# A change to a kernel

A Trainium2 kernel in raw Bass. Each change is traced through the code before it is run; then its result is given, and at the end why.

## The inputs

From the reference program:

~~~python
D_MODEL = 1024
BATCH = 1
SEQ = 128
DEPTH = 2
DEC_BATCH = 1
DEC_SEQ = 512
PAST_LEN = 256
GRID_W = 64
EPS = 1e-6
ROPE_THETA = 10000.0
BLOCK = 128
N_BRANCH = 3
A_HEADS = 8
A_NOPE = 64
A_ROPE = 32
A_QK = A_NOPE + A_ROPE
A_V = 64
Q_LORA = 384
KV_LORA = 256
B_GROUPS = 8
B_WIDTH = 512
B_CHUNK = 128
C_HEADS = 8
C_KV_HEADS = 2
C_GROUP = C_HEADS // C_KV_HEADS
C_HEAD_DIM = 64
WINDOW = 128
P_HEADS = 8
N_KEYS = 128
N_EXPERTS = N_KEYS * N_KEYS
P_QDIM = 256
P_TOPK = 16
TOKEN_BLOCK = 128
IN_SIZES = (Q_LORA, KV_LORA, A_ROPE, 2 * B_WIDTH, C_HEADS * C_HEAD_DIM,
            C_KV_HEADS * C_HEAD_DIM, C_KV_HEADS * C_HEAD_DIM, N_BRANCH * D_MODEL)
IN_DIM = sum(IN_SIZES)
IN_OFFSETS = tuple(sum(IN_SIZES[:i + 1]) for i in range(len(IN_SIZES) - 1))
kernel_name = 'hybrid_diffusion_prefix_trunk_step'
~~~

The reference program's inputs, by name, type and shape:

~~~text
x_prompt: float32 [1, 128, 1024]
x_sample: float32 [1, 512, 1024]
c: float32 [1, 1024]
cache_mla_ckv: float32 [1, 2, 256, 256]
cache_mla_krope: float32 [1, 2, 256, 32]
cache_swa_k: float32 [1, 2, 256, 2, 64]
cache_swa_v: float32 [1, 2, 256, 2, 64]
c_ctx: float32 [1024]
w_mod: float32 [2, 1024, 6144]
b_mod: float32 [2, 6144]
g_attn_norm: float32 [2, 1024]
w_in: float32 [2, 1024, 5536]
g_q_lora: float32 [2, 384]
w_uq: float32 [2, 384, 768]
g_kv_lora: float32 [2, 256]
w_ukv: float32 [2, 256, 1024]
g_qk_a_q: float32 [2, 96]
g_qk_a_k: float32 [2, 96]
w_o_a: float32 [2, 512, 1024]
g_v_b: float32 [2, 512]
w_s_b: float32 [2, 8, 128, 128]
b_s_b: float32 [2, 8, 128]
w_o_b: float32 [2, 512, 1024]
g_qk_c_q: float32 [2, 64]
g_qk_c_k: float32 [2, 64]
sink_c: float32 [2, 8]
w_o_c: float32 [2, 512, 1024]
w_out: float32 [2, 1024, 1024]
g_ffn_norm: float32 [2, 1024]
w_pq: float32 [2, 1024, 2048]
peer_keys: float32 [2, 8, 2, 128, 128]
peer_u: float32 [2, 16384, 1024]
peer_v: float32 [2, 16384, 1024]
~~~

## The kernel

This version passes the check below. Parts that the changes do not touch are left out, as marked.

~~~python
from contextlib import ExitStack
import concourse.bass as bass
from concourse import mybir
ALU = mybir.AluOpType
ACT = mybir.ActivationFunctionType
AX = mybir.AxisListType
F32 = mybir.dt.float32
U32 = mybir.dt.uint32
P = 128
D = 1024
L = 2
NT = 5
NKT = NT + 2
DK = D // P
EPS = 1e-6
H = 8
NOPE, ROPE, AQK = 64, 32, 96
QL, KVL = 384, 256
CD, CKV = 64, 2
TOPK = 16
NEXP = 128 * 128
SLOTS = H * TOPK
NEG = -1e30
LOW = -3.0e38
GAINS = {}
# ... lines 26 to 29 left out
NG = _at
UNIT = 2048
NU = 5
UNITS = ([(("mod", b, k), 2048) for b in range(12) for k in range(2)]
# ... lines 34 to 45 left out
UNO = {}
# ... lines 47 to 50 left out
WTOTAL = _at
# ... lines 52 to 88 left out
STEPS = tensor_steps()
ONE = ("mod", "kv", "cq", "ukv", "u", "uq", "v", "vm", "qc", "kc", "g", "p", "o")
TWO = ("hT", "ckvT", "kaT", "cqT", "kcT", "qT", "s", "PT", "oT", "mT", "pq")
ONES = [s for s in STEPS if s[0] in ONE]
PAIRS = [s for s in STEPS if s[0] in TWO]
ONE_NO = {s: j for j, s in enumerate(ONES)}
PAIR_NO = {s: j for j, s in enumerate(PAIRS)}
NB1, NB2 = 2, 3
LAST_USE = {}
# ... lines 98 to 103 left out
NORMS = ([(("n", 0), NT, D)] + [(("ckv", i), 1, KVL) for i in range(NT)] + [(("cq", i), 1, QL) for i in range(NT)]
# ... lines 105 to 107 left out
NORM_AT = {}
# ... lines 109 to 112 left out
NSTAT = _at
def a_keys(i):
    return [0] if i == 0 else list(range(1, NKT))
def c_keys(i):
    return [0] if i == 0 else [NT, NT + 1] + [t for t in (i - 1, i, i + 1) if 1 <= t < NT]
def unit_keys(u):
    i, r = divmod(u, 2 * H)
    return a_keys(i) if r < H else c_keys(i)
RING = 8
GRP = 4
BODY = 32
TURNS = SLOTS // BODY
NGRP = BODY // GRP
class Signal:
    def __init__(self, sem, layer):
        self.sem, self.layer = sem, layer
    def at(self, l, n):
        return l * self.layer + n
def build(nc, ins, outs):
    with ExitStack() as ctx:
        sb = lambda n, s, d=F32: ctx.enter_context(nc.sbuf_tensor(n, s, d))
        def signal(name, layer):
            return Signal(ctx.enter_context(nc.semaphore(name)), layer)
# ... lines 136 to 138 left out
        big = sb("big", [P, 7168 + 3584])
# ... lines 140 to 153 left out
        base = sb("base", [P, 1])
# ... lines 155 to 158 left out
        scr = lambda a, n: arena[:, S0 + a:S0 + a + n]
# ... lines 160 to 174 left out
        kaT = big[0:AQK, 0:7168].rearrange("p (h t) -> p h t", h=H)
        va = big[:, 7168:].rearrange("p (t n) -> p t n", t=NKT)
        merged = big[:, 0:NT * D].rearrange("p (t n) -> p t n", t=NT)
        g1 = big[:, 5120:7168].rearrange("p (s n) -> p s n", s=2)
        rows = big[:, 0:4096].rearrange("p (s a n) -> p s a n", s=2, a=2)
        grow = big[:, 4096:5120]
        pqT = big[:, 0:16 * NT * P].rearrange("p (q t) -> p q t", q=16)
        kcT = kcv[0:CD, 0:1792].rearrange("p (g t) -> p g t", g=CKV)
        vc = kcv[:, 1792:2688].rearrange("p (t n) -> p t n", t=NKT)
        g2 = kcv[:, 0:2048].rearrange("p (s n) -> p s n", s=2)
        modrow = z[0:2, :, :].rearrange("p t n -> p (t n)")[:, 0:6144]
        zflat = z[:, :, :].rearrange("p t n -> p (t n)")
        h2 = zflat[:, 0:NT * D].rearrange("p (t n) -> p t n", t=NT)
        keys = zflat[:, 5120:7168].rearrange("p (q n) -> p q n", q=16)
        oT = [z[:, i, 0:1536].rearrange("p (k t) -> p k t", k=12) for i in range(NT)]
        ring = [arena[:, r * 2 * D:(r + 1) * 2 * D] for r in range(RING)]
        T0 = RING * 2 * D - S0
        cand = scr(T0, 2048)
        v16 = scr(T0 + 2048, 256)
        i16 = scr(T0 + 2304, 256).bitcast(U32)
        i16f = scr(T0 + 2560, 256)
        tmpk = [zflat[:, 7168 + 256 * r:7168 + 256 * (r + 1)] for r in range(2)]
        cv = zflat[:, 7680:7808]
        ci = zflat[:, 7808:7936].bitcast(U32)
        cab = zflat[:, 7936:8192].bitcast(U32)
        cabf = zflat[:, 8192:8448]
        sel = zflat[:, 8448:8704]
        esum = zflat[:, 8704:8712]
        iota = zflat[:, 8712:8728]
        idx = [scr(T0 + 2816 + 128 * r, 128).bitcast(U32) for r in range(2)]
        gate = [scr(T0 + 3072 + 128 * r, 128) for r in range(2)]
        ihead = scr(T0 + 3328, BODY).bitcast(U32)
        ghead = scr(T0 + 3360, BODY)
        dots = scr(T0 + 3392, BODY)
        gel = scr(T0 + 3424, BODY)
        wts = scr(T0 + 3456, BODY)
        diag = [scr(T0 + 3488 + P * r, P) for r in range(RING)]
        assert T0 + 3488 + RING * P <= 6240
        ps = ctx.enter_context(nc.psum_tensor("ps", [P, 8, 512], F32))
        one = [ps[:, b, :] for b in range(NB1)]
        pair = [ps[:, 2 + 2 * b:4 + 2 * b, :].rearrange("p a n -> p (a n)") for b in range(NB2)]
        acc = [ps[:, 0:2, :].rearrange("p a n -> p (a n)"), pair[2]]
        modd = nc.dram_tensor("mod_rows", [2, 6144], F32, kind="Internal").ap()
        def uses(n, total, b):
            return (total - b + n - 1) // n
# ... lines 220 to 230 left out
        pair_free = [signal(f"pair_free{b}", uses(NB2, len(PAIRS), b)) for b in range(NB2)]
# ... lines 232 to 235 left out
        keys_in = signal("keys_in", 16)
# ... lines 237 to 269 left out
        oT_ready = signal("oT_ready", 2 * NT)
        sg_ready = signal("sg_ready", 6 * NT)
        merge_done = signal("merge_done", 6 * NT)
        mT_ready = signal("mT_ready", NT)
        pq_ready = signal("pq_ready", 16)
        scores_full = signal("scores_full", 2 * NT)
        scores_used = signal("scores_used", 2 * NT)
        cv_ready = signal("cv_ready", NT)
        ce_ready = signal("ce_ready", NT)
        idx_ready = signal("idx_ready", NT)
        head_ready = signal("head_ready", NT * TURNS)
        g_land = [signal(f"g_land{r}", 16 * NT * SLOTS // RING) for r in range(RING)]
        dots_ready = signal("dots_ready", NT * SLOTS // GRP)
        gel_ready = signal("gel_ready", NT * SLOTS // GRP)
        wts_ready = signal("wts_ready", NT * SLOTS // GRP)
        diag_ready = signal("diag_ready", NT * SLOTS)
        slot_used = signal("slot_used", NT * SLOTS + RING)
# ... lines 287 to 289 left out
        waits_passed = signal("waits_passed", 0)
        def alone(eng):
            eng.sem_inc(waits_passed.sem, 1)
        def unit_ap(l, n):
            _, at, size = UNO[n]
            row = ins["weights"][bass.ds(l, 1), at:at + P * size]
            return row.rearrange("a (p n) -> (a p) n", p=P)
        def unit_in(name, k, shape):
            i, _, size = UNO[name]
            return wring[i % NU][:, 0:size].rearrange("p (k n) -> p k n", k=shape)
        def one_of(step):
            return one[ONE_NO[step] % NB1]
        def pair_of(step):
            return pair[PAIR_NO[step] % NB2]
# ... lines 304 to 328 left out
        def _(pool):
            nc.gpsimd.memset(zeros[:], 0.0)
            nc.gpsimd.memset(mhalf[:], -0.5)
            nc.gpsimd.memset(ones[:], 1.0)
            nc.gpsimd.memset(base[:], 0.0).then_inc(const_ready.sem, 1)
            pool.wait_ge(const_ready.sem, 1)
            alone(pool)
            with pool.Fori(0, L) as l:
                for e, (key, cols, width) in enumerate(NORMS):
                    _, at, _, _ = NORM_AT[key]
                    pool.wait_ge(ss_ready.sem, ss_ready.at(l, e + 1))
                    alone(pool)
                    nc.gpsimd.tensor_scalar(ss[:, at:at + cols], ss[:, at:at + cols], 1.0 / width, EPS,
                                            ALU.mult, ALU.add).then_inc(mid_ready.sem, 1)
                    pool.wait_ge(mid_ready.sem, mid_ready.at(l, e + 1))
                    alone(pool)
                    nc.gpsimd.tensor_tensor(rstd[:, at:at + cols], ss[:, at:at + cols],
                                            mhalf[:].to_broadcast([P, cols]), ALU.pow).then_inc(rstd_ready.sem, 1)
                pool.wait_ge(pair_full.sem, pair_full.at(l, len(PAIRS)))
                alone(pool)
                for i in range(NT):
                    with pool.Fori(0, TURNS) as t:
                        pool.wait_ge(head_ready.sem, l * head_ready.layer + t + (i * TURNS + 1))
                        alone(pool)
                        for s in range(BODY):
                            pool.wait_ge(slot_used.sem, l * slot_used.layer + t * BODY + (i * SLOTS + s + 1))
                            alone(pool)
                            pool.indirect_dma_start(
                                out=ring[s % RING], out_offset=None, in_=ins["experts"],
                                in_offset=bass.IndirectOffsetOnAxis(ap=ihead[:, s:s + 1], axis=0)
                            ).then_inc(g_land[s % RING].sem, 16)
                pool.drain().then_inc(layer_end.sem, 1)
                pool.wait_ge(layer_end.sem, layer_end.at(l, 5))
                alone(pool)
        @block.tensor
        def _(pe):
            MM = nc.tensor.matmul
            TR = nc.tensor.transpose
# ... lines 367 to 369 left out
            with pe.Fori(0, L) as l:
                landed = set()
                def unit(name, k):
                    n = UNO[name][0]
                    if name not in landed:
                        landed.add(name)
                        pe.wait_ge(w_land[n % NU].sem, w_land[n % NU].at(l, 16 * (n // NU + 1)))
                    return unit_in(name, 0, k)
                def project(dst, i, name, cols):
                    for k in range(DK):
                        w = unit((name[0], name[1], k // 4), 4)
                        last = MM(dst[:, 0:cols], hT[:, k, i * P:(i + 1) * P], w[:, k % 4, :], start=k == 0, stop=k == DK - 1)
                    return last
                for step in STEPS:
# ... lines 384 to 389 left out
                    elif step in PAIR_NO:
                        j = PAIR_NO[step]
                        if j >= NB2:
                            pe.wait_ge(pair_free[j % NB2].sem, pair_free[j % NB2].at(l, j // NB2))
                        dst = pair_of(step)
                    if kind == "mod":
# ... lines 396 to 525 left out
                    elif kind == "g":
                        t = step[2]
                        if step == ("g", 0, 0):
                            pe.wait_ge(o_moved.sem, o_moved.at(l, 2 * NT))
                        project(dst, t, ("gate", i), 512).then_inc(one_full.sem, 1)
                    elif kind == "p":
                        t, b = step[2], i // 2
# ... lines 533 to 551 left out
                            pe.wait_ge(hT_ready.sem, hT_ready.at(l, 2 * NT))
                        w = unit(("pq", i // 2, 0), 16)
                        for a, b in ((0, 512), (512, NT * P)):
                            for k in range(DK):
                                last = MM(dst[:, a:b], w[:, i % 2 * 8 + k, :], hT[:, k, a:b], start=k == 0, stop=k == DK - 1)
                        last.then_inc(pair_full.sem, 1)
                def key_scores(i):
                    if i == 0:
                        pe.wait_ge(pq_ready.sem, pq_ready.at(l, 16))
                        pe.wait_ge(keys_in.sem, keys_in.at(l, 16))
                        for b in range(NB2):
                            pe.wait_ge(pair_free[b].sem, pair_free[b].at(l, pair_free[b].layer))
                    for half in range(2):
                        if i:
                            pe.wait_ge(scores_used.sem, scores_used.at(l, 2 * (i - 1) + half + 1))
                        for q in range(8):
                            last = MM(pair[half][:, q * P:(q + 1) * P], pqT[:, 8 * half + q, i * P:(i + 1) * P], keys[:, 8 * half + q, :], start=True, stop=True)
                        last.then_inc(scores_full.sem, 1)
                pe.drain().then_inc(slot_used.sem, RING)
                key_scores(0)
                for i in range(NT):
                    if i + 1 < NT:
                        key_scores(i + 1)
                    a = acc[i % 2]
                    if i >= 2:
                        pe.wait_ge(acc_used.sem, acc_used.at(l, i - 1))
                    if i == 0:
                        for b in range(NB1):
                            pe.wait_ge(one_free[b].sem, one_free[b].at(l, one_free[b].layer))
                    for c in range(2):
                        MM(a[:, c * 512:(c + 1) * 512], zeros[:], h2[:, i, c * 512:(c + 1) * 512], start=True, stop=False)
                    with pe.Fori(0, TURNS) as t:
                        for s in range(BODY):
                            pe.wait_ge(diag_ready.sem, l * diag_ready.layer + t * BODY + (i * SLOTS + s + 1))
                            for c in range(2):
                                last = MM(a[:, c * 512:(c + 1) * 512], diag[s % RING], ring[s % RING][:, D + c * 512:D + (c + 1) * 512], start=False, stop=False)
                            last.then_inc(slot_used.sem, 1)
                    for c in range(2):
                        last = MM(a[:, c * 512:(c + 1) * 512], zeros[:], h2[:, i, c * 512:(c + 1) * 512], start=False, stop=True)
# ... lines 591 to 594 left out
        def _(act):
            A = nc.scalar.activation
# ... lines 597 to 602 left out
            with act.Fori(0, L) as l:
# ... lines 604 to 616 left out
                for step in STEPS:
# ... lines 618 to 624 left out
                    if kind == "hT":
                        phase, i = step[1:]
                        act.wait_ge(full.sem, full.at(l, j + 1))
                        A(hT[:, :, i * P:(i + 1) * P], src.rearrange("p (k t) -> p k t", k=DK), ACT.Copy).then_inc(freed.sem, 1)
                        act.drain().then_inc(hT_ready.sem, 1)
                        if step == ("hT", 0, NT - 1):
# ... lines 631 to 677 left out
                    elif kind == "kc":
                        act.wait_ge(full.sem, full.at(l, j + 1))
                        A(kcb[i], src[:, 0:128], ACT.Copy)
                        A(vc[:, i, :], src[:, 128:256], ACT.Copy).then_inc(freed.sem, 1)
                        act.drain().then_inc(kc_in.sem, 1)
                    elif kind == "kcT":
                        act.wait_ge(full.sem, full.at(l, j + 1))
                        A(kcT[:, :, i * P:(i + 1) * P], src[0:CD, 0:256].rearrange("p (g t) -> p g t", g=CKV), ACT.Copy).then_inc(freed.sem, 1)
                        act.drain().then_inc(kcT_ready.sem, 1)
                        if i == 0:
                            act.dma_start(outs["new_swa_k"][0, bass.ds(l, 1)].rearrange("a p g n -> (a p) (g n)"), kcb[0]).then_inc(kv_stored.sem, 16)
                            act.dma_start(outs["new_swa_v"][0, bass.ds(l, 1)].rearrange("a p g n -> (a p) (g n)"), vc[:, 0, :]).then_inc(kv_stored.sem, 16)
                        if i == NT - 1:
                            act.wait_ge(kv_stored.sem, kv_stored.at(l, 32))
                    elif kind == "qT":
                        w = AQK if i % 2 == 0 else CD
                        act.wait_ge(full.sem, full.at(l, j + 1))
                        A(qTb[i % 2][0:w, :], src[0:w, :], ACT.Copy).then_inc(freed.sem, 1)
                        act.drain().then_inc(qT_ready.sem, 1)
                    elif kind == "s":
                        n = len(unit_keys(i)) * P + i % (2 * H) // H
                        act.wait_ge(max_ready.sem, max_ready.at(l, i + 1))
                        if i >= 2:
                            act.wait_ge(pair_full.sem, pair_full.at(l, PAIR_NO[("PT", i - 2)] + 1))
                        A(pb[i % 2][:, 0:n], src[:, 0:n], ACT.Exp, bias=negm[:, i:i + 1], accum_out=rsum[:, i:i + 1]).then_inc(freed.sem, 1)
                        act.drain().then_inc(exp_ready.sem, 1)
                    elif kind == "oT":
                        n = 8 if step[2] == 0 else 4
                        act.wait_ge(full.sem, full.at(l, j + 1))
                        A(oT[i][:, 8 * step[2]:8 * step[2] + n, :], src[:, 0:n * P].rearrange("p (k t) -> p k t", k=n), ACT.Copy).then_inc(freed.sem, 1)
                        act.drain().then_inc(oT_ready.sem, 1)
                        if step == ("oT", NT - 1, 1):
# ... lines 710 to 712 left out
                    elif kind == "g":
                        n = i * NT + step[2]
                        act.wait_ge(full.sem, full.at(l, j + 1))
                        if n >= 2:
                            act.wait_ge(merge_done.sem, merge_done.at(l, n - 1))
                        A(sg[n % 2], src, ACT.Sigmoid).then_inc(freed.sem, 1)
                        act.drain().then_inc(sg_ready.sem, 1)
                    elif kind == "mT":
                        act.wait_ge(full.sem, full.at(l, j + 1))
                        if i >= 2:
                            act.wait_ge(one_full.sem, one_full.at(l, ONE_NO[("o", i - 2, 1)] + 1))
                        A(mT[i % 2], src, ACT.Copy).then_inc(freed.sem, 1)
                        act.drain().then_inc(mT_ready.sem, 1)
                        if i == NT - 1:
                            act.dma_start(grow, row("g_norm")[:, D:2 * D].partition_broadcast(P).rearrange("p a n -> p (a n)")).then_inc(rows_in.sem, 16)
                            for s in range(2):
                                for a, c in ((0, 4), (1, 3)):
                                    act.dma_start(rows[:, s, a, :], modd[s:s + 1, c * D:(c + 1) * D].partition_broadcast(P).rearrange("p a n -> p (a n)")).then_inc(rows_in.sem, 16)
                            act.dma_start(keys, row("keysT").rearrange("a p q n -> (a p) q n")).then_inc(keys_in.sem, 16)
                    elif kind == "pq":
                        act.wait_ge(full.sem, full.at(l, j + 1))
                        A(pqT[:, i, :], src[:, 0:NT * P], ACT.Copy).then_inc(freed.sem, 1)
                        act.drain().then_inc(pq_ready.sem, 1)
                def gate_exp(i):
                    act.wait_ge(cv_ready.sem, cv_ready.at(l, i + 1))
                    A(gate[i % 2], gate[i % 2], ACT.Exp).then_inc(ce_ready.sem, 1)
                gate_exp(0)
                for i in range(NT):
                    if i + 1 < NT:
                        gate_exp(i + 1)
                    with act.Fori(0, TURNS) as t:
                        for g in range(NGRP + 1):
                            n = i * SLOTS // GRP + g
                            if g < NGRP:
                                act.wait_ge(dots_ready.sem, l * dots_ready.layer + t * NGRP + (n + 1))
                                A(gel[:, g * GRP:(g + 1) * GRP], dots[:, g * GRP:(g + 1) * GRP], ACT.Gelu_apprx_tanh).then_inc(gel_ready.sem, 1)
                            if g:
                                act.wait_ge(wts_ready.sem, l * wts_ready.layer + t * NGRP + n)
                                for s in range((g - 1) * GRP, g * GRP):
                                    act.wait_ge(slot_used.sem, l * slot_used.layer + t * BODY + (i * SLOTS + s + 1))
                                    A(diag[s % RING], ident[:], ACT.Copy, scale=wts[:, s:s + 1]).then_inc(diag_ready.sem, 1)
                act.drain().then_inc(layer_end.sem, 1)
                act.wait_ge(layer_end.sem, layer_end.at(l, 5))
        @block.vector
        def _(dve):
            V = nc.vector
            TT, TS, STT = V.tensor_tensor, V.tensor_scalar, V.scalar_tensor_tensor
            dve.wait_ge(cond_ready.sem, 1)
            cflat = cond[:].rearrange("p k s -> p (k s)")
            TT(cflat, cflat, sq[:, 0:2 * DK], ALU.mult).then_inc(cond_ready.sem, 1)
            dve.wait_ge(x_in.sem, 16 * NT)
            dve.wait_ge(const_in.sem, 16 * 3)
            dve.wait_ge(const_ready.sem, 1)
            with dve.Fori(0, L) as l:
                def gain(name, heads):
                    a, n = GAINS[name]
                    return gains[:, a:a + n].unsqueeze(1).to_broadcast([P, heads, n])
                def stat(key):
                    e, at, cols, _ = NORM_AT[key]
                    return e, ss[:, at:at + cols], rstd[:, at:at + cols]
                def squares(key, src, width):
                    e, s, _ = stat(key)
                    V.tensor_tensor_reduce(out=sq[:, 0:width], in0=src, in1=src, scale=1.0, scalar=0.0,
                                           op0=ALU.mult, op1=ALU.add, accum_out=s).then_inc(ss_ready.sem, 1)
                def head_squares(key, src3, heads, n):
                    e, s, _ = stat(key)
                    t = sq[:, 0:heads * n].rearrange("p (h n) -> p h n", h=heads)
                    TT(t, src3, src3, ALU.mult)
                    dve.drain()
                    V.tensor_reduce(s, t, AX.X, ALU.add).then_inc(ss_ready.sem, 1)
                def wait_rstd(key):
                    e, _, r = stat(key)
                    dve.wait_ge(rstd_ready.sem, rstd_ready.at(l, e + 1))
                    return r
                def head_norm(key, src3, heads, n, gname):
                    r = wait_rstd(key)
                    TT(src3, src3, r.unsqueeze(2).to_broadcast([P, heads, n]), ALU.mult)
                    dve.drain()
                    TT(src3, src3, gain(gname, heads), ALU.mult)
                    dve.drain()
                def rotate(src3, heads, half, tile, at):
                    c = rope[:, tile - 1, at:at + half].unsqueeze(1).to_broadcast([P, heads, half])
                    s = rope[:, tile - 1, at + half:at + 2 * half].unsqueeze(1).to_broadcast([P, heads, half])
# ... lines 796 to 920 left out
                for step in STEPS:
# ... lines 922 to 926 left out
                    elif kind == "PT":
# ... lines 928 to 930 left out
                        if i >= 2:
                            dve.wait_ge(o_done.sem, o_done.at(l, i - 1))
                        V.tensor_copy(ptb[i % 2][:, 0:n], pair_of(step)[:, 0:n]).then_inc(pair_free[j % NB2].sem, 1)
                        dve.drain().then_inc(pt_ready.sem, 1)
                    elif kind == "O" and i % H == H - 1:
# ... lines 936 to 942 left out
                        TT(otok[:, 512 * m:512 * (m + 1)].rearrange("p (h n) -> p h n", h=H),
                           one[m].rearrange("p (h n) -> p h n", h=H), r.unsqueeze(2).to_broadcast([P, H, 64]), ALU.mult).then_inc(o_moved.sem, 1)
                    elif kind == "p":
                        bc, t = step[1:]
# ... lines 947 to 952 left out
                        if b == 0:
                            TT(m, one_of(step), sg[n % 2], ALU.mult).then_inc(one_free[j % NB1].sem, 1)
                            dve.drain().then_inc(merge_done.sem, 1)
                        else:
                            TT(sq[:, 0:512], one_of(step), sg[n % 2], ALU.mult).then_inc(one_free[j % NB1].sem, 1)
                            dve.drain()
                            TT(m, m, sq[:, 0:512], ALU.add).then_inc(merge_done.sem, 1)
                            dve.drain()
                    elif kind == "o":
# ... lines 962 to 965 left out
                        dve.wait_ge(one_full.sem, one_full.at(l, j + 1))
                        TT(sq[:, 0:512], one_of(step), g1[:, min(i, 1), c * 512:(c + 1) * 512], ALU.mult).then_inc(one_free[j % NB1].sem, 1)
                        dve.drain()
                        xs = x[:, i, c * 512:(c + 1) * 512]
# ... lines 970 to 974 left out
                for w in (1, 2, 4, 8):
                    TS(iota[:, w:2 * w], iota[:, 0:w], float(w), None, ALU.add)
                    dve.drain()
                def top16(vals, inds, src, tmp):
                    V.max(vals[:, 0:8], src)
                    dve.drain()
                    V.max_index(inds[:, 0:8], vals[:, 0:8], src)
                    V.match_replace(tmp, vals[:, 0:8], src, LOW)
                    dve.drain()
                    V.max(vals[:, 8:16], tmp)
                    dve.drain()
                    V.max_index(inds[:, 8:16], vals[:, 8:16], tmp)
                def choose_experts(i):
                    for half in range(2):
                        dve.wait_ge(scores_full.sem, scores_full.at(l, 2 * i + half + 1))
                        alone(dve)
                        for q in range(8):
                            n = half * 8 + q
                            top16(v16[:, n * 16:(n + 1) * 16], i16[:, n * 16:(n + 1) * 16],
                                  pair[half][:, q * P:(q + 1) * P], tmpk[q % 2][:, 0:P])
                        dve.drain().then_inc(scores_used.sem, 1)
                    vv = v16.rearrange("p (h e k) -> p h e k", h=H, e=2)
                    c4 = cand.rearrange("p (h a b) -> p h a b", h=H, a=16)
                    TT(c4, vv[:, :, 0, :].unsqueeze(3).to_broadcast([P, H, 16, 16]),
                       vv[:, :, 1, :].unsqueeze(2).to_broadcast([P, H, 16, 16]), ALU.add)
                    V.tensor_copy(i16f, i16)
                    dve.drain()
                    for h in range(H):
                        top16(cv[:, h * 16:(h + 1) * 16], ci[:, h * 16:(h + 1) * 16], cand[:, h * 256:(h + 1) * 256], tmpk[h % 2])
                    dve.drain()
                    g3 = gate[i % 2].rearrange("p (h k) -> p h k", h=H)
                    cv3 = cv.rearrange("p (h k) -> p h k", h=H)
                    TT(g3, cv3, cv3[:, :, 0:1].to_broadcast([P, H, 16]), ALU.subtract)
                    TS(cab[:, 0:128], ci, 4, None, ALU.logical_shift_right)
                    TS(cab[:, 128:256], ci, 15, None, ALU.bitwise_and)
                    dve.drain().then_inc(cv_ready.sem, 1)
                    V.tensor_copy(cabf, cab)
                    dve.drain()
                    fi = i16f.rearrange("p (h e k) -> p h e k", h=H, e=2)
                    for e in range(2):
                        pos = cabf[:, e * 128:(e + 1) * 128].rearrange("p (h k) -> p h k", h=H)
                        TT(c4, pos.unsqueeze(3).to_broadcast([P, H, 16, 16]),
                           iota.unsqueeze(1).unsqueeze(1).to_broadcast([P, H, 16, 16]), ALU.is_equal)
                        dve.drain()
                        TT(c4, c4, fi[:, :, e, :].unsqueeze(2).to_broadcast([P, H, 16, 16]), ALU.mult)
                        dve.drain()
                        V.tensor_reduce(sel[:, e * 128:(e + 1) * 128], cand.rearrange("p (n a) -> p n a", a=16), AX.X, ALU.add)
                        dve.drain()
                    STT(sel[:, 0:128], sel[:, 0:128], 128.0, sel[:, 128:256], ALU.mult, ALU.add)
                    dve.drain()
                    TS(idx[i % 2], sel[:, 0:128], base[:], None, ALU.add)
                    dve.wait_ge(ce_ready.sem, ce_ready.at(l, i + 1))
                    V.tensor_reduce(esum, g3, AX.X, ALU.add)
                    dve.drain()
                    V.reciprocal(esum, esum)
                    dve.drain()
                    TT(g3, g3, esum.unsqueeze(2).to_broadcast([P, H, 16]), ALU.mult)
                    dve.drain()
                dve.wait_ge(pq_ready.sem, pq_ready.at(l, 16))
                choose_experts(0)
                for i in range(NT):
                    if i + 1 < NT:
                        choose_experts(i + 1)
                    with dve.Fori(0, TURNS) as t:
                        dve.drain()
                        V.tensor_copy(ihead, idx[i % 2][:, bass.ds(t * BODY, BODY)])
                        V.tensor_copy(ghead, gate[i % 2][:, bass.ds(t * BODY, BODY)])
                        dve.drain().then_inc(head_ready.sem, 1)
                        for g in range(NGRP + 1):
                            n = i * SLOTS // GRP + g
                            if g < NGRP:
                                for s in range(g * GRP, (g + 1) * GRP):
                                    r = s % RING
                                    dve.wait_ge(g_land[r].sem, l * g_land[r].layer + t * (16 * BODY // RING) + 16 * (i * SLOTS // RING + s // RING + 1))
                                    last = V.tensor_tensor_reduce(out=sq[:], in0=ring[r][:, 0:D], in1=h2[:, i, :], scale=1.0, scalar=0.0,
                                                                  op0=ALU.mult, op1=ALU.add, accum_out=dots[:, s:s + 1])
                                    if s % GRP < GRP - 1:
                                        dve.drain()
                                last.then_inc(dots_ready.sem, 1)
                                dve.drain()
                            if g:
                                dve.wait_ge(gel_ready.sem, l * gel_ready.layer + t * NGRP + n)
                                a, b = (g - 1) * GRP, g * GRP
                                TT(wts[:, a:b], gel[:, a:b], ghead[:, a:b], ALU.mult).then_inc(wts_ready.sem, 1)
                    dve.wait_ge(acc_full.sem, acc_full.at(l, i + 1))
                    TT(sq[:], acc[i % 2], g2[:, min(i, 1), :], ALU.mult).then_inc(acc_used.sem, 1)
                    dve.drain()
                    TT(x[:, i, :], x[:, i, :], sq[:], ALU.add)
                    dve.drain()
                TS(base[:], base[:], float(NEXP), None, ALU.add)
                dve.drain().then_inc(layer_end.sem, 1)
# ... lines 1066 to 1099 left out
        for name, (_, at, size) in UNO.items():
# ... lines 1101 to 1120 left out
    pos = np.arange(4 * P)
# ... lines 1122 to 1130 left out
_OUTS = {
# ... lines 1132 to 1134 left out
def kernel(**inputs):
    import concourse.bacc as _bacc
    from concourse.bass_utils import run_bass_kernel_spmd as _run
    nc = _bacc.Bacc("TRN2", target_bir_lowering=False, num_devices=1)
    arrays = lay_out(inputs)
    ins = {n: nc.dram_tensor(f"in_{n}", v.shape, mybir.dt.from_np(v.dtype), kind="ExternalInput").ap() for n, v in arrays.items()}
    outs = {n: nc.dram_tensor(f"out_{n}", s, F32, kind="ExternalOutput").ap() for n, s in _OUTS.items()}
    build(nc, ins, outs)
    r = _run(nc, [{f"in_{n}": v for n, v in arrays.items()}], core_ids=[0])
    return tuple(r.results[0][f"out_{n}"] for n in _OUTS)
~~~

## The check

Each version is built for the chip and then run in the instruction-level simulator with its race detector on. The run must end, and the outputs must be finite and agree with the reference within bounds. A version can fail by a data race, a semaphore race, a deadlock, NaN or inf, wrong values, a read of memory that it has not written, or a refusal by the build. The simulator fills memory that was never written with NaN and refuses most reads of bytes that still belong to an earlier tile.

## Change 1, to the kernel above

~~~diff
--- before.py
+++ after.py
@@ -119,10 +119,12 @@
     i, r = divmod(u, 2 * H)
     return a_keys(i) if r < H else c_keys(i)
 RING = 8
-GRP = 4
+GRP = 2
 BODY = 32
 TURNS = SLOTS // BODY
 NGRP = BODY // GRP
+HALF = BODY // 2
+REFILL = NGRP // 2 + 1
 class Signal:
     def __init__(self, sem, layer):
         self.sem, self.layer = sem, layer
@@ -178,7 +180,7 @@
         g1 = big[:, 5120:7168].rearrange("p (s n) -> p s n", s=2)
         rows = big[:, 0:4096].rearrange("p (s a n) -> p s a n", s=2, a=2)
         grow = big[:, 4096:5120]
-        pqT = big[:, 0:16 * NT * P].rearrange("p (q t) -> p q t", q=16)
+        pqT = big[:, 0:16 * NT * P].rearrange("p (t q n) -> p t q n", t=NT, q=16)
         kcT = kcv[0:CD, 0:1792].rearrange("p (g t) -> p g t", g=CKV)
         vc = kcv[:, 1792:2688].rearrange("p (t n) -> p t n", t=NKT)
         g2 = kcv[:, 0:2048].rearrange("p (s n) -> p s n", s=2)
@@ -189,27 +191,28 @@
         oT = [z[:, i, 0:1536].rearrange("p (k t) -> p k t", k=12) for i in range(NT)]
         ring = [arena[:, r * 2 * D:(r + 1) * 2 * D] for r in range(RING)]
         T0 = RING * 2 * D - S0
-        cand = scr(T0, 2048)
-        v16 = scr(T0 + 2048, 256)
-        i16 = scr(T0 + 2304, 256).bitcast(U32)
-        i16f = scr(T0 + 2560, 256)
-        tmpk = [zflat[:, 7168 + 256 * r:7168 + 256 * (r + 1)] for r in range(2)]
-        cv = zflat[:, 7680:7808]
-        ci = zflat[:, 7808:7936].bitcast(U32)
-        cab = zflat[:, 7936:8192].bitcast(U32)
-        cabf = zflat[:, 8192:8448]
-        sel = zflat[:, 8448:8704]
-        esum = zflat[:, 8704:8712]
-        iota = zflat[:, 8712:8728]
-        idx = [scr(T0 + 2816 + 128 * r, 128).bitcast(U32) for r in range(2)]
-        gate = [scr(T0 + 3072 + 128 * r, 128) for r in range(2)]
-        ihead = scr(T0 + 3328, BODY).bitcast(U32)
-        ghead = scr(T0 + 3360, BODY)
-        dots = scr(T0 + 3392, BODY)
-        gel = scr(T0 + 3424, BODY)
-        wts = scr(T0 + 3456, BODY)
-        diag = [scr(T0 + 3488 + P * r, P) for r in range(RING)]
-        assert T0 + 3488 + RING * P <= 6240
+        cand = scr(T0, 512)
+        sc4 = scr(T0 + 512, 512)
+        v16 = scr(T0 + 1024, 64)
+        i16 = scr(T0 + 1088, 64).bitcast(U32)
+        i16f = scr(T0 + 1152, 64)
+        tmpk = [scr(T0 + 1216 + 256 * r, 256) for r in range(2)]
+        cv = scr(T0 + 1728, BODY)
+        ci = scr(T0 + 1760, BODY).bitcast(U32)
+        cab = scr(T0 + 1792, 2 * BODY).bitcast(U32)
+        cabf = scr(T0 + 1856, 2 * BODY)
+        sel = scr(T0 + 1920, 2 * BODY)
+        esum = scr(T0 + 1984, 2)
+        iota = scr(T0 + 1992, 16)
+        inext = scr(T0 + 2016, BODY).bitcast(U32)
+        gnext = scr(T0 + 2048, BODY)
+        ihead = scr(T0 + 2080, BODY).bitcast(U32)
+        ghead = scr(T0 + 2112, BODY)
+        dots = scr(T0 + 2144, BODY)
+        gel = scr(T0 + 2176, BODY)
+        wts = scr(T0 + 2208, BODY)
+        diag = [scr(T0 + 2240 + P * r, P) for r in range(RING)]
+        assert T0 + 2240 + RING * P <= 6240
         ps = ctx.enter_context(nc.psum_tensor("ps", [P, 8, 512], F32))
         one = [ps[:, b, :] for b in range(NB1)]
         pair = [ps[:, 2 + 2 * b:4 + 2 * b, :].rearrange("p a n -> p (a n)") for b in range(NB2)]
@@ -273,11 +276,10 @@
         mT_ready = signal("mT_ready", NT)
         pq_ready = signal("pq_ready", 16)
         scores_full = signal("scores_full", 2 * NT)
-        scores_used = signal("scores_used", 2 * NT)
-        cv_ready = signal("cv_ready", NT)
-        ce_ready = signal("ce_ready", NT)
-        idx_ready = signal("idx_ready", NT)
-        head_ready = signal("head_ready", NT * TURNS)
+        scores_ready = signal("scores_ready", 2 * NT)
+        cv_ready = signal("cv_ready", NT * TURNS + 1)
+        ce_ready = signal("ce_ready", NT * TURNS + 1)
+        half_ready = signal("half_ready", 2 * NT * TURNS + 1)
         g_land = [signal(f"g_land{r}", 16 * NT * SLOTS // RING) for r in range(RING)]
         dots_ready = signal("dots_ready", NT * SLOTS // GRP)
         gel_ready = signal("gel_ready", NT * SLOTS // GRP)
@@ -348,9 +350,9 @@
                 alone(pool)
                 for i in range(NT):
                     with pool.Fori(0, TURNS) as t:
-                        pool.wait_ge(head_ready.sem, l * head_ready.layer + t + (i * TURNS + 1))
-                        alone(pool)
                         for s in range(BODY):
+                            if s % HALF == 0:
+                                pool.wait_ge(half_ready.sem, l * half_ready.layer + t * 2 + (2 * i * TURNS + s // HALF + 1))
                             pool.wait_ge(slot_used.sem, l * slot_used.layer + t * BODY + (i * SLOTS + s + 1))
                             alone(pool)
                             pool.indirect_dma_start(
@@ -555,23 +557,20 @@
                             for k in range(DK):
                                 last = MM(dst[:, a:b], w[:, i % 2 * 8 + k, :], hT[:, k, a:b], start=k == 0, stop=k == DK - 1)
                         last.then_inc(pair_full.sem, 1)
-                def key_scores(i):
-                    if i == 0:
-                        pe.wait_ge(pq_ready.sem, pq_ready.at(l, 16))
-                        pe.wait_ge(keys_in.sem, keys_in.at(l, 16))
-                        for b in range(NB2):
-                            pe.wait_ge(pair_free[b].sem, pair_free[b].at(l, pair_free[b].layer))
-                    for half in range(2):
-                        if i:
-                            pe.wait_ge(scores_used.sem, scores_used.at(l, 2 * (i - 1) + half + 1))
-                        for q in range(8):
-                            last = MM(pair[half][:, q * P:(q + 1) * P], pqT[:, 8 * half + q, i * P:(i + 1) * P], keys[:, 8 * half + q, :], start=True, stop=True)
-                        last.then_inc(scores_full.sem, 1)
+                pe.wait_ge(pq_ready.sem, pq_ready.at(l, 16))
+                pe.wait_ge(keys_in.sem, keys_in.at(l, 16))
+                for b in range(NB2):
+                    pe.wait_ge(pair_free[b].sem, pair_free[b].at(l, pair_free[b].layer))
+                for n in range(2 * NT):
+                    i, half = divmod(n, 2)
+                    if n >= NB2:
+                        pe.wait_ge(scores_ready.sem, scores_ready.at(l, n - NB2 + 1))
+                    for q in range(8):
+                        last = MM(pair[n % NB2][:, q * P:(q + 1) * P], pqT[:, i, 8 * half + q, :], keys[:, 8 * half + q, :], start=True, stop=True)
+                    last.then_inc(scores_full.sem, 1)
+                pe.wait_ge(scores_ready.sem, scores_ready.at(l, 2 * NT))
                 pe.drain().then_inc(slot_used.sem, RING)
-                key_scores(0)
-                for i in range(NT):
-                    if i + 1 < NT:
-                        key_scores(i + 1)
+                for i in range(NT):
                     a = acc[i % 2]
                     if i >= 2:
                         pe.wait_ge(acc_used.sem, acc_used.at(l, i - 1))
@@ -731,21 +730,25 @@
                             act.dma_start(keys, row("keysT").rearrange("a p q n -> (a p) q n")).then_inc(keys_in.sem, 16)
                     elif kind == "pq":
                         act.wait_ge(full.sem, full.at(l, j + 1))
-                        A(pqT[:, i, :], src[:, 0:NT * P], ACT.Copy).then_inc(freed.sem, 1)
+                        A(pqT[:, :, i, :], src[:, 0:NT * P].rearrange("p (t n) -> p t n", t=NT), ACT.Copy).then_inc(freed.sem, 1)
                         act.drain().then_inc(pq_ready.sem, 1)
-                def gate_exp(i):
-                    act.wait_ge(cv_ready.sem, cv_ready.at(l, i + 1))
-                    A(gate[i % 2], gate[i % 2], ACT.Exp).then_inc(ce_ready.sem, 1)
-                gate_exp(0)
-                for i in range(NT):
-                    if i + 1 < NT:
-                        gate_exp(i + 1)
+                for n in range(2 * NT):
+                    i, half = divmod(n, 2)
+                    act.wait_ge(scores_full.sem, scores_full.at(l, n + 1))
+                    A(pqT[:, i, 8 * half:8 * half + 8, :], pair[n % NB2].rearrange("p (q k) -> p q k", q=8), ACT.Copy)
+                    act.drain().then_inc(scores_ready.sem, 1)
+                act.wait_ge(cv_ready.sem, cv_ready.at(l, 1))
+                A(gnext, gnext, ACT.Exp).then_inc(ce_ready.sem, 1)
+                for i in range(NT):
                     with act.Fori(0, TURNS) as t:
                         for g in range(NGRP + 1):
                             n = i * SLOTS // GRP + g
                             if g < NGRP:
                                 act.wait_ge(dots_ready.sem, l * dots_ready.layer + t * NGRP + (n + 1))
                                 A(gel[:, g * GRP:(g + 1) * GRP], dots[:, g * GRP:(g + 1) * GRP], ACT.Gelu_apprx_tanh).then_inc(gel_ready.sem, 1)
+                            if g == 4:
+                                act.wait_ge(cv_ready.sem, l * cv_ready.layer + t + (i * TURNS + 2))
+                                A(gnext, gnext, ACT.Exp).then_inc(ce_ready.sem, 1)
                             if g:
                                 act.wait_ge(wts_ready.sem, l * wts_ready.layer + t * NGRP + n)
                                 for s in range((g - 1) * GRP, g * GRP):
@@ -984,62 +987,67 @@
                     V.max(vals[:, 8:16], tmp)
                     dve.drain()
                     V.max_index(inds[:, 8:16], vals[:, 8:16], tmp)
-                def choose_experts(i):
-                    for half in range(2):
-                        dve.wait_ge(scores_full.sem, scores_full.at(l, 2 * i + half + 1))
-                        alone(dve)
-                        for q in range(8):
-                            n = half * 8 + q
-                            top16(v16[:, n * 16:(n + 1) * 16], i16[:, n * 16:(n + 1) * 16],
-                                  pair[half][:, q * P:(q + 1) * P], tmpk[q % 2][:, 0:P])
-                        dve.drain().then_inc(scores_used.sem, 1)
-                    vv = v16.rearrange("p (h e k) -> p h e k", h=H, e=2)
-                    c4 = cand.rearrange("p (h a b) -> p h a b", h=H, a=16)
-                    TT(c4, vv[:, :, 0, :].unsqueeze(3).to_broadcast([P, H, 16, 16]),
-                       vv[:, :, 1, :].unsqueeze(2).to_broadcast([P, H, 16, 16]), ALU.add)
+                def choose_keys(turn, part):
+                    if part == 0:
+                        V.tensor_copy(sc4, big[:, bass.ds(turn * 512, 512)])
+                        dve.drain()
+                    for q in range(2 * part, 2 * part + 2):
+                        top16(v16[:, q * 16:(q + 1) * 16], i16[:, q * 16:(q + 1) * 16], sc4[:, q * P:(q + 1) * P], tmpk[q % 2][:, 0:P])
+                    dve.drain()
+                v4 = v16.rearrange("p (h e k) -> p h e k", h=2, e=2)
+                c4 = cand.rearrange("p (h a b) -> p h a b", h=2, a=16)
+                g3 = gnext.rearrange("p (h k) -> p h k", h=2)
+                cv3 = cv.rearrange("p (h k) -> p h k", h=2)
+                wide = [P, 2, 16, 16]
+                def choose_pairs():
+                    TT(c4, v4[:, :, 0, :].unsqueeze(3).to_broadcast(wide), v4[:, :, 1, :].unsqueeze(2).to_broadcast(wide), ALU.add)
                     V.tensor_copy(i16f, i16)
                     dve.drain()
-                    for h in range(H):
-                        top16(cv[:, h * 16:(h + 1) * 16], ci[:, h * 16:(h + 1) * 16], cand[:, h * 256:(h + 1) * 256], tmpk[h % 2])
-                    dve.drain()
-                    g3 = gate[i % 2].rearrange("p (h k) -> p h k", h=H)
-                    cv3 = cv.rearrange("p (h k) -> p h k", h=H)
-                    TT(g3, cv3, cv3[:, :, 0:1].to_broadcast([P, H, 16]), ALU.subtract)
-                    TS(cab[:, 0:128], ci, 4, None, ALU.logical_shift_right)
-                    TS(cab[:, 128:256], ci, 15, None, ALU.bitwise_and)
+                    for h in range(2):
+                        top16(cv[:, h * 16:(h + 1) * 16], ci[:, h * 16:(h + 1) * 16], cand[:, h * 256:(h + 1) * 256], tmpk[h])
+                    dve.drain()
+                    TT(g3, cv3, cv3[:, :, 0:1].to_broadcast([P, 2, 16]), ALU.subtract)
+                    TS(cab[:, 0:BODY], ci, 4, None, ALU.logical_shift_right)
+                    TS(cab[:, BODY:2 * BODY], ci, 15, None, ALU.bitwise_and)
                     dve.drain().then_inc(cv_ready.sem, 1)
                     V.tensor_copy(cabf, cab)
                     dve.drain()
-                    fi = i16f.rearrange("p (h e k) -> p h e k", h=H, e=2)
-                    for e in range(2):
-                        pos = cabf[:, e * 128:(e + 1) * 128].rearrange("p (h k) -> p h k", h=H)
-                        TT(c4, pos.unsqueeze(3).to_broadcast([P, H, 16, 16]),
-                           iota.unsqueeze(1).unsqueeze(1).to_broadcast([P, H, 16, 16]), ALU.is_equal)
-                        dve.drain()
-                        TT(c4, c4, fi[:, :, e, :].unsqueeze(2).to_broadcast([P, H, 16, 16]), ALU.mult)
-                        dve.drain()
-                        V.tensor_reduce(sel[:, e * 128:(e + 1) * 128], cand.rearrange("p (n a) -> p n a", a=16), AX.X, ALU.add)
-                        dve.drain()
-                    STT(sel[:, 0:128], sel[:, 0:128], 128.0, sel[:, 128:256], ALU.mult, ALU.add)
-                    dve.drain()
-                    TS(idx[i % 2], sel[:, 0:128], base[:], None, ALU.add)
-                    dve.wait_ge(ce_ready.sem, ce_ready.at(l, i + 1))
+                def choose_rows(e):
+                    pos = cabf[:, e * BODY:(e + 1) * BODY].rearrange("p (h k) -> p h k", h=2)
+                    fi = i16f.rearrange("p (h e k) -> p h e k", h=2, e=2)
+                    TT(c4, pos.unsqueeze(3).to_broadcast(wide), iota.unsqueeze(1).unsqueeze(1).to_broadcast(wide), ALU.is_equal)
+                    dve.drain()
+                    TT(c4, c4, fi[:, :, e, :].unsqueeze(2).to_broadcast(wide), ALU.mult)
+                    dve.drain()
+                    V.tensor_reduce(sel[:, e * BODY:(e + 1) * BODY], cand.rearrange("p (n a) -> p n a", a=16), AX.X, ALU.add)
+                    dve.drain()
+                def choose_gates(count):
+                    STT(sel[:, 0:BODY], sel[:, 0:BODY], 128.0, sel[:, BODY:2 * BODY], ALU.mult, ALU.add)
+                    dve.wait_ge(ce_ready.sem, count)
                     V.tensor_reduce(esum, g3, AX.X, ALU.add)
                     dve.drain()
+                    TS(inext, sel[:, 0:BODY], base[:], None, ALU.add)
                     V.reciprocal(esum, esum)
                     dve.drain()
-                    TT(g3, g3, esum.unsqueeze(2).to_broadcast([P, H, 16]), ALU.mult)
-                    dve.drain()
-                dve.wait_ge(pq_ready.sem, pq_ready.at(l, 16))
-                choose_experts(0)
-                for i in range(NT):
-                    if i + 1 < NT:
-                        choose_experts(i + 1)
+                    TT(g3, g3, esum.unsqueeze(2).to_broadcast([P, 2, 16]), ALU.mult)
+                    dve.drain()
+                def refill(half):
+                    a, b = half * HALF, (half + 1) * HALF
+                    V.tensor_copy(ihead[:, a:b], inext[:, a:b])
+                    V.tensor_copy(ghead[:, a:b], gnext[:, a:b])
+                    dve.drain().then_inc(half_ready.sem, 1)
+                dve.wait_ge(scores_ready.sem, scores_ready.at(l, 2 * NT))
+                choose_keys(0, 0)
+                choose_keys(0, 1)
+                choose_pairs()
+                choose_rows(0)
+                choose_rows(1)
+                choose_gates(ce_ready.at(l, 1))
+                refill(0)
+                for i in range(NT):
                     with dve.Fori(0, TURNS) as t:
                         dve.drain()
-                        V.tensor_copy(ihead, idx[i % 2][:, bass.ds(t * BODY, BODY)])
-                        V.tensor_copy(ghead, gate[i % 2][:, bass.ds(t * BODY, BODY)])
-                        dve.drain().then_inc(head_ready.sem, 1)
+                        refill(1)
                         for g in range(NGRP + 1):
                             n = i * SLOTS // GRP + g
                             if g < NGRP:
@@ -1056,6 +1064,17 @@
                                 dve.wait_ge(gel_ready.sem, l * gel_ready.layer + t * NGRP + n)
                                 a, b = (g - 1) * GRP, g * GRP
                                 TT(wts[:, a:b], gel[:, a:b], ghead[:, a:b], ALU.mult).then_inc(wts_ready.sem, 1)
+                            if g < 2:
+                                choose_keys(t + (i * TURNS + 1), g)
+                            elif g == 3:
+                                choose_pairs()
+                            elif g in (4, 5):
+                                choose_rows(g - 4)
+                            elif g == 7:
+                                choose_gates(l * ce_ready.layer + t + (i * TURNS + 2))
+                            elif g == REFILL:
+                                dve.drain()
+                                refill(0)
                     dve.wait_ge(acc_full.sem, acc_full.at(l, i + 1))
                     TT(sq[:], acc[i % 2], g2[:, min(i, 1), :], ALU.mult).then_inc(acc_used.sem, 1)
                     dve.drain()
~~~

### Trace

**Step 1. The hunks.**
- Constants: `GRP` 4→2, so `NGRP` = 16. `HALF` = 16, `REFILL` = 9.
- `pqT` view of `big` becomes tile-major (t q n).
- Choice scratch leaves `zflat` for `scr(T0..)` and shrinks to two heads. New names are `sc4`, `inext`, `gnext`; `idx` and `gate` go.
- Semaphores: `scores_used`, `idx_ready`, `head_ready` go. `scores_ready` and `half_ready` come. `cv_ready` and `ce_ready` become 21 per layer.
- Pool waits on `half_ready` twice a turn.
- PE computes all ten score halves over three PSUM pairs, then releases `slot_used`.
- ACT writes pq copies in the new layout, copies scores over `pqT`, and exponentiates once a turn.
- DVE spreads the next turn's choice over g = 0, 1, 3, 4, 5, 7 and refills at 9.

**Step 2. Does the new pqT layout hit live data?** Tile i, query q sits at 2048i + 128q, ending at 10240 of `big`'s 10752. The first pq copy now touches 0, 2048, 4096, 6144 and 8192 at once, over `rows`, `grow`, the `g1` area and `va`. PE waits `hT_ready.at(l, 2 * NT)` in the branch before the pq matmuls. That point needs h2 of every tile, so the reads of `rows` and `grow` that build h2 precede it, as do the "o" reads of `g1`. Attention over `va` is older. The copy's shapes are [128,5,128] on both sides, PSUM to SBUF, legal on ScalarE.

**Step 3. Score rotation.** n = 0, 1, 2 write pairs 0, 1, 2 (banks 2-3, 4-5, 6-7). n = 3 returns to pair 0 and waits `scores_ready` 1, the copy of n = 0. n = 9 waits 7, the copy of n = 6, also pair 0. No bank is read by ACT while PE writes it. ACT overwrites `pqT[:, i, 8*half:...]` after `scores_full` n+1, and only matmul n reads those columns. `acc[1]` is pair 2, and `pe.wait_ge(scores_ready.sem, scores_ready.at(l, 2 * NT))` comes before any accumulation. Each copy is followed by `act.drain()` carrying the increment. Closed.

**Step 4. Are the columns for a turn the right ones?** Turn T reads `big[512T : 512T+512]`: T = 0 gives tile 0, q 0..3, two heads with both halves. T = 6 gives 3072 = 2048 + 8·128, tile 1, q 8..11, heads 4 and 5. The old order was head-major with e inside, so `(h e k)` with h=2 agrees. T = 19 ends at 10240. The last trip asks for T = 20: columns 10240..10752. Out of bounds or unwritten? It ends exactly at `big`'s end, and these are `va` tile 6 of 7, filled in attention for key tile 6 that `a_keys` names. The data is finite and the result is never gathered, since Pool has no turn 20. No exp overflow: the maximum of each head is subtracted first.

**Step 5. Scratch overlaps.** Offsets from T0: cand 0-512, sc4 -1024, v16 -1088, i16 -1152, i16f -1216, tmpk -1728, cv -1760, ci -1792, cab -1856, cabf -1920, sel -1984, esum 1984-1986, iota 1992-2008, inext 2016-2048, gnext -2080, ihead -2112, ghead -2144, dots -2176, gel -2208, wts -2240, diag -3264. Disjoint, and smaller than before.
iota is the odd one: DVE fills it after STEPS, now in the arena at 16384 + 1992. The doubling chain needs column 0, whose write lies in the left-out lines 970-974. Is anyone else still using that scratch? The last `mT` reads by PE end before DVE's `one_full` wait in the last "o" step, and `sg` is read by DVE. PE then needs hT and weights, whose places are left out. The arena sizes fit 5·2048 of weights and 5120 of hT ahead of S0, but no printed line proves it. A residual doubt stays.

**Step 6. Counts of half_ready.** Prologue refill(0) gives 1; turn T gives 2T+2 by refill(1) and 2T+3 by refill(0). Pool at turn 0 waits 1, then 2; turn 1 waits 3, 4; turn 19 waits 39, 40. Total 41 = `2 * NT * TURNS + 1`. cv and ce: 1 + 20 = 21. The DVE wait at turn T is T+2, and ACT's cv wait is T+2. Layer 1 starts at 41 and 21. One engine increments each. Closed.

**Step 7. Is ihead overwritten under a gather?** refill(0) at g = 9 writes columns 0..15. DVE passed the `g_land` waits for slots 14, 15 at g = 7, and those for 0..13 before; a landed gather has used its index. `ghead[14:16]` was read at g = 8; g = 9 reads 16, 17. refill(1) writes 16..31 at the next turn's start, after slot 31's landing at g = 15 and the `ghead` read at g = 16, followed by `dve.drain()`. Closed for both halves.

**Step 8. inext and gnext.** refill(1) copies both at the turn's start and drains. choose_pairs rewrites `gnext` at g = 3, and choose_gates rewrites `inext` at g = 7. ACT's Exp runs between the cv drain at g = 3 and the ce wait at g = 7. In choose_gates the STT on `sel` has no drain of its own, but the drain after the `esum` reduce precedes `TS(inext, ...)`. The Trainium skill's VectorE page warns that a same-engine read after write needs more than program order; every dependent pair here has a drain between, including v16 after part 1, cab before cabf, and sc4 before max. tmpk[0] is reused two calls later, past drains.

**Step 9. Deadlock?** DVE at g = 7 waits for ACT's Exp in g = 4. ACT reaches it after dots 5, wts 3 and `slot_used` for slots 4, 5 (values 5, 6, under the initial 8), all given earlier. DVE at g = 9 needs slots 18, 19, so PE must have used 10, 11. That needs wts group 5, issued by DVE at g = 6. Pool for slot 16 needs refill(1), issued at the start. The first `slot_used` release follows `scores_ready` 10, on which neither PE nor ACT waits for Pool. The last DVE trip ends with wts 16, so ACT, PE and `acc_full` complete. No cycle.

**Step 10. GRP = 2 and sq.** Even s drains after the reduce, odd s drains after the increment, so `sq` writes stay ordered. dots columns of turn T+1 are rewritten after DVE has seen all of turn T's gel. wts[0:2] is rewritten after ACT's next Gelu, which its strict queue places behind the old diag copies. ring reuse passes through dots, gel, wts, diag and `slot_used`.

**Step 11. Removed alone calls.** Pool's `half_ready` wait is followed by another wait, then `alone(pool)`, so the gather still follows a separate increment. DVE's `alone` stood before V.max; now a tensor_copy follows the wait. Consecutive waits with register values also stand on ACT for wts and `slot_used`. The operands of the new instructions are SBUF, at 4-byte dtypes.

**Step 12. Forecast.** No fault follows from the printed lines. The riskiest new access is refill(0) on `ihead` in mid-turn, closed by `dve.wait_ge(g_land[r].sem, ...)` for slots up to 15 by g = 7. What remains is iota's early write in the arena and the read of turn 20, the latter in bounds and unused. The version is expected to pass.

Verdict before the run: it passes the check (chance of passing: 84 in 100).

### Result

The version passed the check.

## Why change 1 passed

A near version deadlocked:

~~~text
DeadlockException: Deadlock detected!
simulate(): machine quiescent with 16 timeline(s) still parked — deadlock:
  Core 0: PL waits for PE, PE waits for ACT, ACT waits for DVE, DVE waits for PL.
  The program has branches, so an instruction said to be still to come may never run.
  Core 0: PL is stuck at I-979 (EventSemaphore, just before kernel.py:358): slot_used (Sem179) is 0 and must be >= 1. PE I-6372 (Matmult, kernel.py:585) would add 1, but comes 1 instruction after I-6371, where PE is stuck; 159 more instructions would add to it.
[cut]
~~~

From that version to this one:

~~~diff
--- before.py
+++ after.py
@@ -570,4 +570,5 @@
                     last.then_inc(scores_full.sem, 1)
                 pe.wait_ge(scores_ready.sem, scores_ready.at(l, 2 * NT))
+                pe.drain().then_inc(slot_used.sem, RING)
                 for i in range(NT):
                     a = acc[i % 2]
~~~

The result rests on a credit: `pe.drain().then_inc(slot_used.sem, RING)`. Pool waits for `i * SLOTS + s + 1` before gathering a slot, and PE adds 1 only after multiplying a slot. Without the credit, slot 0 needs 1 while the count is 0.

The near version lacks only this line, and its message shows the ring: Pool parked on `slot_used` "is 0 and must be >= 1", DVE waiting for Pool (likely at `g_land`), ACT for DVE (likely `dots_ready`), PE for ACT (likely `diag_ready`). The Matmult that "would add 1" comes one instruction after PE's stop. It and the "159 more" make 160 = NT·BODY accumulate increments in the code, none reachable.

With 8 granted, Pool fills slots 0 to 7 and the chain turns. Slot 8 needs 9, the credit plus PE's use of slot 0; `slot_used` has `NT * SLOTS + RING` = 648 per layer, which matches. The changed code puts ten score halves, rotating over three PSUM pairs, and the wait `scores_ready.at(l, 2 * NT)` before the credit. None of that work waits for Pool's gathers, so the grant is always reached.

The half refills also hold: `refill(0)` at g = 9 comes after the landing waits for slots 0 to 15. The rule comes from the code's counts and the message.

The trace in hindsight. Step 9 decided it: it placed the first `slot_used` release after `scores_ready` 10, saw that this waits on no gather, and used "the initial 8". That release is exactly what the near version lacks. Steps 6 and 7 recount correctly: `half_ready` ends at 41, and slots 14 and 15 are waited for at g = 7.

Step 11 is false where it says "The operands of the new instructions are SBUF": the new ACT score copy reads `pair[n % NB2]`, which is PSUM, and its destination `pqT` is SBUF. ScalarE may read PSUM, so nothing fails.

Steps 2 and 5 rested partly on left-out lines, and step 5's placing of weights and hT ahead of S0 was a guess. The pass settles the iota and layout doubts for the simulator only; a chip run is not run.

To carry over. When a change moves work around a ring of slots whose consumer returns the slots, check that the initial credit equals the ring depth, is counted in the per-layer total, and is issued after work that never waits for the fills that this credit releases.
